# A change to a kernel

A Trainium2 kernel in raw Bass. Each change is traced through the code before it is run; then its result is given, and at the end why.

## The inputs

From the reference program:

~~~python
D_MODEL = 1024
BATCH = 1
SEQ = 1024
DEPTH = 1
DEC_BATCH = 8
DEC_SEQ = 4
PAST_LEN = 1024
PAGE_SIZE = 128
HEAD_DIM = 64
MIX_W = D_MODEL
ATT_W = MIX_W // 2
SB_HEADS = ATT_W // HEAD_DIM
SB_BIAS_INIT = -7.0
CONV_CH = MIX_W - ATT_W
CONV_WIDTH = 31
IN_W = 3 * ATT_W + 2 * CONV_CH
Q_BLOCK = 128
N_EXPERTS = 16
N_EXPERT_GROUPS = 4
EXPERTS_PER_GROUP = N_EXPERTS // N_EXPERT_GROUPS
TOP_K = 2
D_EXPERT = D_MODEL // 2
EPS = 1e-6
kernel_name = 'hymba_stickbreak_conformer_moe_step'
_drawn_inputs = setup_inputs
def setup_inputs(seed: int = 0) -> dict:
    key = jax.random.key(seed)
    ks = jax.random.split(key, 32)
    f32 = jnp.float32
    n_pages = PAST_LEN // PAGE_SIZE
    n_used = DEC_BATCH * n_pages
    n_pool = n_used + n_used // 4
    nrm = lambda k, shape, s: jax.random.normal(k, shape, f32) * s
    page_table = jax.random.permutation(ks[5], n_pool)[:n_used].reshape(DEC_BATCH, n_pages).astype(jnp.int32)
    return {
        'x_prompt': nrm(ks[0], (BATCH, SEQ, D_MODEL), 1.0),
        'x_sample': nrm(ks[1], (DEC_BATCH, DEC_SEQ, D_MODEL), 1.0),
        'cache_k': nrm(ks[2], (DEPTH, n_pool, PAGE_SIZE, SB_HEADS, HEAD_DIM), 1.0),
        'cache_v': nrm(ks[3], (DEPTH, n_pool, PAGE_SIZE, SB_HEADS, HEAD_DIM), 1.0),
        'state_conv': nrm(ks[4], (DEPTH, DEC_BATCH, CONV_WIDTH - 1, CONV_CH), 0.5),
        'page_table': page_table,
        'c_prompt': nrm(ks[6], (BATCH, D_MODEL), 1.0),
        'c_sample': nrm(ks[7], (DEC_BATCH, D_MODEL), 1.0),
        'w_ada': nrm(ks[8], (DEPTH, D_MODEL, 6 * D_MODEL), 0.5 * D_MODEL ** -0.5),
        'b_ada': nrm(ks[9], (DEPTH, 6 * D_MODEL), 0.02),
        'norm_mix': 1.0 + nrm(ks[10], (DEPTH, D_MODEL), 0.05),
        'norm_ffn': 1.0 + nrm(ks[11], (DEPTH, D_MODEL), 0.05),
        'w_in': nrm(ks[12], (DEPTH, D_MODEL, IN_W), D_MODEL ** -0.5),
        'q_norm': 1.0 + nrm(ks[13], (DEPTH, HEAD_DIM), 0.05),
        'k_norm': 1.0 + nrm(ks[14], (DEPTH, HEAD_DIM), 0.05),
        'sb_bias': SB_BIAS_INIT + nrm(ks[25], (DEPTH, SB_HEADS), 0.1),
        'conv_w': nrm(ks[15], (DEPTH, CONV_WIDTH, CONV_CH), CONV_WIDTH ** -0.5),
        'conv_b': nrm(ks[16], (DEPTH, CONV_CH), 0.02),
        'conv_ln_g': 1.0 + nrm(ks[17], (DEPTH, CONV_CH), 0.05),
        'conv_ln_b': nrm(ks[18], (DEPTH, CONV_CH), 0.02),
        'w_out': nrm(ks[19], (DEPTH, MIX_W, D_MODEL), MIX_W ** -0.5),
        'w_router': nrm(ks[20], (D_MODEL, N_EXPERTS), D_MODEL ** -0.5),
        'b_router': nrm(ks[21], (N_EXPERTS,), 0.01),
        'w_gate': nrm(ks[22], (DEPTH, N_EXPERTS, D_MODEL, D_EXPERT), D_MODEL ** -0.5),
        'w_up': nrm(ks[23], (DEPTH, N_EXPERTS, D_MODEL, D_EXPERT), D_MODEL ** -0.5),
        'w_down': nrm(ks[24], (DEPTH, N_EXPERTS, D_EXPERT, D_MODEL), D_EXPERT ** -0.5),
    }
def setup_inputs(seed=0):
    import zlib
    import numpy as np
    out = dict(_drawn_inputs(seed))
    spreads = {}
    factors = {'cache_k': 7.533,
     'cache_v': 5.912,
     'q_norm': 8.0,
     'sb_bias': 6.979,
     'conv_b': 5.156,
     'conv_ln_g': 4.128,
     'conv_ln_b': 8.0}
    for name, (base, spread) in spreads.items():
        noise = np.random.default_rng([zlib.crc32(name.encode()), seed]).standard_normal(out[name].shape)
        drawn = base * np.exp(spread * noise) if base else spread * noise
        out[name] = jnp.asarray(drawn.astype(out[name].dtype))
    for name, factor in factors.items():
        out[name] = (out[name] * factor).astype(out[name].dtype)
    return out
~~~

## The kernel

This version passes the check below. Parts that the changes do not touch are left out, as marked.

~~~python
from contextlib import ExitStack
import concourse.bass as bass
from concourse import mybir
F32 = mybir.dt.float32
BF16 = mybir.dt.bfloat16
I32 = mybir.dt.int32
ALU = mybir.AluOpType
ACT = mybir.ActivationFunctionType
AX_X = mybir.AxisListType.X
P = 128
EPS = 1e-6
NEG = -1.0e30
class Chain:
    def __init__(self, eng, sem):
        self.eng, self.sem, self.n = eng, sem, 0
    def put(self, ins):
        self.n += 1
        ins.then_inc(self.sem, 1)
    def wait(self, back=0):
        if self.n - back > 0:
            self.eng.wait_ge(self.sem, self.n - back)
    def reset(self):
        self.wait()
        self.eng.sem_clear(self.sem)
        self.n = 0
def decoder_step(nc, x_prompt, x_sample, cache_k, cache_v, state_conv, page_table, c_prompt, c_sample,
                 w_ada, b_ada, norm_mix, norm_ffn, w_in, q_norm, k_norm, sb_bias, conv_w, conv_b, conv_ln_g,
                 conv_ln_b, w_out, w_router, b_router, w_gate, w_up, w_down,
                 y_prompt, y_sample, new_k_prompt, new_v_prompt, new_conv_prompt,
                 new_k_sample, new_v_sample, new_conv_sample):
    SEQ, D = x_prompt.shape[1:]
# ... lines 32 to 37 left out
    CW, CC = conv_w.shape[1:]
    TAIL = CW - 1
    E, _, F = w_gate.shape[1:]
    EG = 4
    EPG = E // EG
    KD = D // P
# ... lines 44 to 47 left out
    NCH = CC // P
    NCHUNK = w_in.shape[2] // 512
    NADA = w_ada.shape[2] // D
    UR = P // 2
    MU = (2 * TOK + E * (UR - 1)) // UR
    UNITS_GROUP = (2 * TOK + E // EG * (UR - 1)) // UR
    MP = UNITS_GROUP + UNITS_GROUP % 2
    MT = MP + 4
    MB = MU // 2
    NC = MT + MB
    assert MB <= MP and UR <= NC and TOK // UR + 1 <= NC
    KF = F // P
    assert AW == 512 and CC == 512 and D == 1024 and PAGE == P and NS == 32 and F == 512
# ... lines 61 to 75 left out
    def rows_of(vec, parts, reps=1, width=None, offset=0):
        width = width or vec.shape[-1]
        return bass.AP(vec.tensor, vec.offset + offset, [[0, parts], [0, reps], [1, width]])
    ctx = ExitStack()
    with ctx:
        def sb(name, shape, dt=F32):
            return ctx.enter_context(nc.sbuf_tensor(name, shape, dt))
        def sem(name):
            return ctx.enter_context(nc.semaphore(name))
        big = sb("big", [P, 24576])
        mid = sb("mid", [P, 8192])
        low = sb("low", [P, 9400])
        cvT = sb("cvT", [P, NCH, TOK])
# ... lines 89 to 93 left out
        before = sb("before", [P, P], BF16)
# ... lines 95 to 100 left out
        cw = sb("cw", [P, NCH, 36])
# ... lines 102 to 112 left out
        idx = sb("idx", [P, MT, NIDX], I32)
        w_slot = sb("w_slot", [P, MT])
# ... lines 115 to 120 left out
        pass_exp = sb("pass_exp", [P, 2 * MT], I32)
# ... lines 122 to 137 left out
        NEB = 2
# ... lines 139 to 141 left out
        ex_col = sb("ex_col", [P, NEB], I32)
        eo_col = sb("eo_col", [P, NEB], I32)
        ew_slot = sb("ew_slot", [P, NEB])
# ... lines 145 to 150 left out
        bank = ctx.enter_context(nc.psum_tensor("bank", [P, 8, 512], F32))
# ... lines 152 to 176 left out
        glu_x = low[:, 0:NCH * GX].rearrange("p (c n) -> p c n", c=NCH)
        SX = TAIL + DS
        G0 = NCH * GX
        glu_s = low[:, G0:G0 + NCH * DB * SX].rearrange("p (c b n) -> p c b n", c=NCH, b=DB)
        B0 = G0 + NCH * DB * SX
        NLBUF = 3
        ada_late_sb = low[:, B0:B0 + NLBUF * D].rearrange("p (s n) -> p s n", s=NLBUF)
        modT = low[:, B0 + NLBUF * D:B0 + NLBUF * D + 4 * P].rearrange("p (w c n) -> p w c n", w=2, c=2)
        grow = low[:, B0 + NLBUF * D + 4 * P:B0 + NLBUF * D + 4 * P + AC]
        early_row = low[0:1, B0:B0 + 3 * D]
        ln_a = big[:, 15368:17416].rearrange("p (c n) -> p c n", c=NCH)
        ln_b = big[:, 12288:14336].rearrange("p (c n) -> p c n", c=NCH)
# ... lines 189 to 210 left out
        assert S0 + 1560 + P <= O0
# ... lines 212 to 218 left out
        v_pg = low[:, B0:B0 + NPG * AW].rearrange("p (g n) -> p g n", g=NPG)
# ... lines 220 to 224 left out
        assert 20008 + 2 * P <= O0 and NT * E <= 2 * P
        x1 = low[:, 0:3 * D].rearrange("p (t n) -> p t n", t=3)
        h2 = [low[:, 3 * D:4 * D], low[:, B0 + 3 * D:B0 + 4 * D]]
        mod2 = low[:, B0:B0 + 3 * D].rearrange("p (w n) -> p w n", w=3)
        gffn = h2[1]
        mod2_s = low[:, G0:G0 + 3 * AC].rearrange("p (w n) -> p w n", w=3)
        gffn_s = low[:, G0 + 3 * AC:G0 + 4 * AC]
        assert G0 >= 4 * D and G0 + 4 * AC <= B0 and B0 + 4 * D <= 9400
# ... lines 233 to 249 left out
        r_cmp = small(2 * MT * E)
        r_nt, r_end, r_from = small(E), small(E), small(E)
        r_gu, r_gm, r_half, r_cut, r_shift = small(EG), small(1), small(1), small(1), small(1)
        r_te, r_bu = small(2 * MT), small(MB)
        r_zero, r_ze = small(2, E), small(2)
        r_units = small(1)
        r_au = small(MT)
        r_slot, r_row, r_unit, r_up, r_w = (small(2 * NT) for _ in range(5))
        r_tok, r_far, r_smp, r_t2 = (small(MT) for _ in range(4))
        assert R0[0] <= 8192
# ... lines 260 to 280 left out
        b_unit = early(NBT, NEB)
        b_tok, b_far = early(NEB), early(NEB)
        assert EB0[0] <= 16384
# ... lines 284 to 288 left out
        b_id = early(NBT, 2, NEB, dt=BF16)
        b_at32 = early(NBT, P)
        b_tw = early(NBT, NEB)
# ... lines 292 to 297 left out
        assert EB0[0] <= 17416
        GONE = 32768.0
        at_row = low[:, 4 * D:4 * D + NT * UR].bitcast(BF16).rearrange("p (a n) -> p a n", n=UR)
        T0 = 4 * D + NT * UR
        tile_id = low[:, T0:T0 + NT * 3 * NC].bitcast(BF16).rearrange("p (a w n) -> p a w n", w=3, n=NC)
        T1 = T0 + NT * 3 * NC
        at_row32 = low[:, T1:T1 + 2 * NT * UR].rearrange("p (a n) -> p a n", n=UR)
        tile_w = low[:, T1 + 2 * NT * UR:T1 + 2 * NT * (UR + NC)].rearrange("p (a n) -> p a n", n=NC)
        assert T1 + 2 * NT * (UR + NC) <= 9400
        wts = big[:, :].rearrange("p (s n) -> p s n", s=2)
        wg_sb = wts[:, :, 0:4096].rearrange("p s (k n) -> p s k n", k=KD)
# ... lines 309 to 311 left out
        xe = big[:, 12288:12288 + NEB * D].rearrange("p (s n) -> p s n", s=NEB)
        xeT = big[:, 14336:14336 + NEB * D].rearrange("p (s k n) -> p s k n", s=NEB, k=KD)
        acte = xt[:, :, F:2 * F]
        acteT = cv_flat[:, 0:NEB * F].rearrange("p (s k n) -> p s k n", s=NEB, k=KF)
        ye = cv_flat[:, NEB * F:NEB * F + NEB * D].rearrange("p (s n) -> p s n", s=NEB)
        xg = mid[:, 0:2048].rearrange("p (s n) -> p s n", s=2)
        xgT = mid[:, 2048:4096].rearrange("p (s k n) -> p s k n", s=2, k=KD)
# ... lines 319 to 324 stand in the diff
        names = ("c_in const_in pool_const c_sig c_silu cT_ps cT_sb st_ps st_sb ada_used rows_done late_used "
                 "late_rows mod1_in modT_ps modT_sb qkw_in "
                 "x_sq x_var x_rstd h_ready hT_ps hT_sb mm_chunk sg_done glu_done qk_sq qk_var qk_rstd qk_scaled "
                 "qk_done v_done post_ps glu_sb q_sb k_sb qkT_st conv_st "
# ... lines 329 to 331 left out
                 "tok_ready col_ready exp_ready tiles_ready "
                 "xg_ps xgT_sb xgT_hi g_mm u_mm g_sig g_act act_done aT_ps aT_sb y_mm y_done x1_st "
                 "v_in dve_c pool_c").split()
        S = {n: sem(n) for n in names}
        first = ("x_sq x_var x_rstd h_ready hT_ps hT_sb mm_chunk sg_done glu_done qk_sq qk_var qk_rstd qk_scaled "
                 "qk_done v_done post_ps glu_sb q_sb").split()
        third = ("ln_mean ln_cent ln_sq ln_var ln_dv ln_std ln_norm ln_sig ln_done mod2_in mix_mm x1_tmp x1_done "
                 "x2_sq x2_var x2_rstd h2_done h2_ps").split()
        S |= {n: S[m] for n, m in zip(third, first, strict=True)}
        routing = {"z_ready": ("s_scan", DB), "mask_ready": ("s_a", DB), "rank_ready": ("s_at", DB),
                   "part_ready": ("s_keep", 2 * DB), "hot_ready": ("s_at_sb", 2 * DB),
                   "row32_ready": ("s_o_all", DB), "slots_done": ("s_o_ps", DB)}
# ... lines 344 to 351 left out
        N0 = {n: counted.get(m, NT) for n, m in zip(third, first, strict=True)}
        N0 |= {n: n0 for n, (_, n0) in (routing | merging).items()}
        ada_in = [sem(f"ada_in{i}") for i in range(NEARLY)]
        late_in = [sem(f"late_in{i}") for i in range(NLBUF)]
        brow_in = [sem(f"brow_in{i}") for i in range(2)]
        rows_stored = [sem(f"rows_stored{i}") for i in range(2)]
        x_in = [sem(f"x_in{i}") for i in range(2)]
        kv_st = [sem(f"kv_st{i}") for i in range(2)]
        stage_in = [sem(f"stage_in{i}") for i in range(2)]
# ... lines 361 to 371 left out
        e_w_in, E_W0 = ada_in[0:3], 16 + 16 * DB
        EARLY = 16
        x1_st, X1_ST0 = (S["x1_st"], S["qkw_in"], S["mod1_in"]), (16, 0, 32)
        K0 = 16
        w_in_in = [sem(f"w_in_in{i}") for i in range(NCHUNK)] + [S["w_attn_in"], S["w_conv_in"], S["x1_st"]]
        h2_stored = [sem(f"h2_stored{i}") for i in range(2)]
        wg_in = [sem(f"wg_in{i}") for i in range(2)]
        wu_in = [sem(f"wu_in{i}") for i in range(2)]
        wd_in = [sem(f"wd_in{i}") for i in range(2)]
        xg_in = [sem(f"xg_in{i}") for i in range(2)]
        xb_in = [sem(f"xb_in{i}") for i in range(2)]
        xb_smp_in = [sem(f"xb_smp_in{i}") for i in range(2)]
        smp_st = [sem(f"smp_st{i}") for i in range(2)]
        grow_in = [sem(f"grow_in{i}") for i in range(2)]
        out_st = [sem(f"out_st{i}") for i in range(2)]
# ... lines 387 to 403 left out
        def settle(eng):
            eng.sem_inc(settled, 1)
# ... lines 406 to 416 left out
        assert NTP == 8 and NPG == 8 and DB == 8 and CYCLES == 2 * DB and KS == 2 * PAGE
# ... lines 418 to 423 left out
        assert all([SUB[3 * c + i][0] for i in range(3)] == [2 * c, 2 * c, 2 * c + 1] for c in range(CYCLES))
# ... lines 425 to 441 left out
        def _(sp):
# ... lines 443 to 448 left out
            def load_bias(w):
                sp.dma_start(brow[:, w % 2, :], bass.AP(b_ada.tensor, w * D, [[AC, 4], [0, NS], [1, AC]]))\
# ... lines 451 to 486 left out
            const(taps_in[0:CW, :], conv_w[0])
            const(taps_in[CW:CW + 1, :], conv_b)
            const(taps_in[CW + 1:CW + 2, :], conv_ln_g)
            const(taps_in[CW + 2:CW + 3, :], conv_ln_b)
# ... lines 491 to 494 left out
            const(bb[:, :], bass.AP(sb_bias.tensor, 0, [[0, P], [1, H]]))
            for j in range(4):
                const(bs[NS * j:NS * (j + 1), :], bass.AP(sb_bias.tensor, 0, [[1, H], [0, DS], [1, 1]]))
            const(pt[:, :], page_table.rearrange("b g -> (b g)").rearrange("(a n) -> a n", a=1))
            const(wr[:, :, :], w_router.rearrange("(k p) e -> p k e", p=P))
            const(br[:, :], bass.AP(b_router.tensor, 0, [[0, P], [1, E]]))
            const(qkw[:, 0, :], bass.AP(q_norm.tensor, 0, [[0, P], [1, HD]]))
            const(qkw[:, 1, :], bass.AP(k_norm.tensor, 0, [[0, P], [1, HD]]))
            assert n_const[0] == 16 * N_CONST
# ... lines 504 to 538 left out
            def store_sample():
# ... lines 540 to 544 left out
                for j in range(4):
                    sp.dma_start(bass.AP(new_conv_sample.tensor, (TAIL - DS) * CC + j * P,
# ... lines 547 to 553 left out
            def pages_of(b):
                return [sp.value_load(pt[0:1, bass.ds(b * NPG + g, 1)], min_val=0, max_val=NPOOL - 1) for g in range(NPG)]
            def load_keys(b, pages):
                for g in range(NPG):
                    sp.wait_ge(S["kt_ps"], 8 * b + g + 1)
                    sp.dma_start(k_pg[g], ck[bass.ds(pages[g], 1), :, :].rearrange("a p n -> (a p) n"))\
                        .then_inc(k_in[g], 16)
            def load_values(b, pages):
                sp.wait_ge(S["s_pv"], b + 1)
                for g in range(NPG):
                    sp.dma_start(v_pg[:, g, :], cv[bass.ds(pages[g], 1), :, :].rearrange("a p n -> (a p) n"))\
                        .then_inc(S["v_in"], 16)
                sp.wait_ge(kv_st[0], 32 * 5)
                sp.dma_start(v_new, vs_out[bass.ds(b * DS, DS), :]).then_inc(S["v_in"], 16)
            for t in range(NT):
# ... lines 569 to 574 left out
                loads = [None if m is None or m + NLBUF >= NLATE * KD else m + NLBUF for m in after]
                if loads[0] is not None:
# ... lines 577 to 586 left out
                for m in loads[1:]:
                    if m is not None:
# ... lines 589 to 631 left out
            for w in range(3):
                base = ((2, 4, 3)[w] - 2) * NS * D
                sp.dma_start(mod2[:, w, :], bass.AP(mods_d.tensor, base, [[0, P], [1, D]])).then_inc(S["mod2_in"], 16)
            sp.dma_start(gffn, bass.AP(norm_ffn.tensor, 0, [[0, P], [1, D]])).then_inc(S["mod2_in"], 16)
            sp.wait_ge(S["ln_sum"], N0["ln_sum"] + 2)
            for w in range(3):
                base = ((2, 4, 3)[w] - 2) * NS * D
                for j in range(4):
                    sp.dma_start(mod2_s[NS * j:NS * (j + 1), w, :],
                                 bass.AP(mods_d.tensor, base + D + AC * j, [[D, DB], [0, DS], [1, AC]]))\
                        .then_inc(S["mod2_in"], 16)
            sp.dma_start(gffn_s, bass.AP(norm_ffn.tensor, 0, [[AC, 4], [0, NS], [1, AC]])).then_inc(S["mod2_in"], 16)
            def load_early_expert(ws):
                for w in ws:
                    sp.dma_start((wg_sb, wu_sb, wd_sb)[w][:, 0, :, :],
                                 (w_gate, w_up, w_down)[w][0, bass.ds(chosen, 1), :, :].rearrange("a (k p) n -> p (a k) n", p=P))\
# ... lines 648 to 666 left out
            sp.dma_start(gate_row[:, 0, :], bass.AP(g2_d.tensor, 0, [[0, P], [1, D]])).then_inc(S["e_grow_in"], 16)
            sp.wait_ge(S["tiles_ready"], 1)
            def pass_experts(held, first, n):
                return [[sp.value_load(held[0:1, bass.ds(2 * (first + d) + x, 1)], min_val=0, max_val=E - 1)
                         for x in range(2)] for d in range(n)]
            def load_w(w_sb, w_d, arrived, new, held):
                for x in range(2):
                    src = w_d[0, bass.ds(new[x], 1), :, :].rearrange("a (k p) n -> p (a k) n", p=P)
                    if held[x] is None:
                        sp.dma_start(w_sb[:, x, :, :], src).then_inc(arrived[x], 16)
                    else:
                        sp.dma_start(w_sb[:, x, :, :], src, cond=new[x] != held[x]).then_inc(arrived[x], 16)
            e0, = pass_experts(zero_exp, 0, 1)
            held = sp.value_load(early_exp[0:1, 0:1], min_val=0, max_val=E - 1)
            for landed in e_w_in:
                sp.wait_ge(landed, E_W0 + 16)
            sp.wait_ge(S["e_gu"], N0["e_gu"] + 2 * NEB)
            load_w(wg_sb, w_gate, wg_in, e0, (held, None))
            load_w(wu_sb, w_up, wu_in, e0, (held, None))
            sp.dma_start(wd_sb[:, 1, :, :], w_down[0, bass.ds(e0[1], 1), :, :].rearrange("a (k p) n -> p (a k) n", p=P))\
                .then_inc(wd_in[1], 16)
            sp.wait_ge(S["tiles_ready"], 2)
            e1, e2 = pass_experts(first_exp, 1, 2)
# ... lines 690 to 711 stand in the diff
                    refill(2 * i + 1 + d, *e[d:d + 3])
            for x in range(2):
                for landed, last in ((wg_in, 48), (wu_in, 32), (wd_in, 32)):
                    sp.wait_ge(landed[x], 32 * pairs_used + last)
                    settle(sp)
        @block.gpsimd
        def _(pool):
# ... lines 719 to 731 left out
            for m in (identf, identb):
                ins = pool.affine_select(out=m[:, :], in_=m[:, :], compare_op=ALU.not_equal, fill=1.0, base=0,
                                         pattern=[[-1, P]], channel_multiplier=1)
                if m is identf:
# ... lines 736 to 742 left out
            for v, base, step in ((ramp_i[:, 0:NC], 0, 1), (ramp_i[:, NC:NC + EG], EG, -1),
# ... lines 744 to 748 left out
                                  (ramp_i[:, NC + EG + E + NCAP + 2 * NT + NG:], MT, 1)):
                pool.iota(v, pattern=[[step, v.shape[1]]], base=base, channel_multiplier=0)
# ... lines 751 to 788 left out
            t_smp = cv_tmp.rearrange("p (c b n) -> p c b n", c=NCH, b=DB)
            def per_channel(k):
                return cw[:, :, k:k + 1].unsqueeze(3).broadcast_to([P, NCH, DB, DS])
            c.put(pool.tensor_tensor(y_smp, glu_s[:, :, :, 0:DS], per_channel(0), ALU.mult))
            for tap in range(1, CW):
                c.put(pool.tensor_tensor(t_smp, glu_s[:, :, :, tap:tap + DS], per_channel(tap), ALU.mult))
# ... lines 795 to 797 left out
            c.put(pool.tensor_tensor(y_smp, y_smp, per_channel(CW), ALU.add))
# ... lines 799 to 819 left out
            def rows_at(col):
                return bass.IndirectOffsetOnAxis(ap=col, axis=0)
            for t in range(NT):
                pool.wait_ge(S["x2_var"], N0["x2_var"] + t + 1)
                pool.tensor_tensor(st[:, 2:3], st[:, 0:1], mhalf[:, 0:1], ALU.pow).then_inc(S["x2_rstd"], 1)
                if t == NBT + 1:
# ... lines 826 to 829 left out
                    for s in range(NEB):
# ... lines 831 to 840 left out
            for s in range(NEB):
# ... lines 842 to 847 left out
            def gather_x(t, s, cols):
                pool.tensor_copy(x_col[:, s:s + 1], idx[:, bass.ds(t, 1), 0]).then_inc(S["col_ready"], 1)
# ... lines 850 to 853 left out
            def gather_out(t, s, cols, nth, before=None):
                pool.tensor_copy(o_col[:, s, :], idx[:, bass.ds(t, 1), 1:].rearrange("p a n -> p (a n)"))\
                    .then_inc(S["col_ready"], 1)
                pool.wait_ge(S["col_ready"], cols)
                if before is not None:
# ... lines 859 to 864 left out
                if before is not None:
                    pool.wait_ge(out_st[1 - s], before + EARLY)
                pool.wait_ge(xb_smp_in[s], nth)
# ... lines 868 to 877 left out
            for s in range(NEB):
# ... lines 879 to 882 left out
            for s in range(NEB):
                pool.wait_ge(out_st[s], EARLY)
            gather_out(0, 0, 1, 16)
            pool.wait_ge(S["xg_ps"], 1)
            gather_x(2, 0, 2)
            def step(t, d, nth):
                pool.wait_ge(S["xg_ps"], t + 2)
                settle(pool)
                gather_x(t + 3, 1 - d, 2 * t + 3)
                pool.wait_ge(S["y_done"], t + 2)
                settle(pool)
                scatter_out(d)
                gather_out(t + 1, 1 - d, 2 * t + 4, 16 * nth + 16 * d, 16 * nth)
            pool.wait_ge(S["tiles_ready"], 3)
            pairs_used = pool.value_load(n_pairs[0:1, 0:1], min_val=1, max_val=MP // 2 - 1)
            step(0, 0, 1)
            with pool.Fori(0, MP // 2) as i, pool.If(i < pairs_used):
                step(2 * i + 1, 1, i + 1)
                step(2 * i + 2, 0, i + 2)
# ... lines 902 to 912 left out
        def _(act):
# ... lines 914 to 947 left out
            def evac_taps():
                act.wait_ge(S["st_ps"], 1)
                nc.scalar.activation(cw[:, :, 0:CW + 3],
                                     bank[:, 7, 0:NCH * 64].rearrange("p (k n) -> p k n", k=NCH)[:, :, 0:CW + 3],
# ... lines 952 to 954 left out
            def evac_state(j):
                act.wait_ge(S["st_ps"], j + 2)
                for ch in range(NCH):
                    nc.scalar.activation(
                        glu_s[:, ch, 4 * j:4 * j + 4, 0:TAIL],
                        bank[:, 7, ch * 120:(ch + 1) * 120].rearrange("p (b n) -> p b n", b=4),
                        ACT.Copy).then_inc(S["st_sb"], 1)
            def evac_post(t):
                if t < NTP:
                    act.wait_ge(S["post_ps"], 3 * t + 1)
                    nc.scalar.activation(glu_x[:, :, TAIL + t * P:TAIL + (t + 1) * P],
                                         bank[:, 7, :].rearrange("p (k n) -> p k n", k=NCH), ACT.Copy)\
# ... lines 967 to 978 left out
                else:
                    act.wait_ge(S["post_ps"], 3 * t + 3)
                    nc.scalar.activation(glu_s[:, :, :, TAIL:],
                                         bank[:, 7, 0:P].rearrange("p (c b n) -> p c b n", c=NCH, b=DB),
# ... lines 983 to 1138 left out
            def ln_gate(j):
# ... lines 1140 to 1143 left out
                for ch in range(NCH):
                    nc.scalar.activation(ln_b[:, ch, 0:n], cvT[:, ch, c0:c0 + n], ACT.Sigmoid,
                                         scale=cw[:, ch, CW + 1:CW + 2], bias=cw[:, ch, CW + 2:CW + 3])\
                        .then_inc(S["ln_sig"], 1)
# ... lines 1148 to 1226 left out
            act.wait_ge(S["xg_ps"], 1)
# ... lines 1228 to 1230 left out
            act.wait_ge(S["tiles_ready"], 3)
# ... lines 1232 to 1237 left out
            def step(t, d):
                act.wait_ge(S["xg_ps"], t + 2)
                turned_lo(1 - d)
                turned_act(t, d)
                act.wait_ge(S["g_mm"], t + 2)
                gate_sigmoid(1 - d)
# ... lines 1244 to 1255 left out
        def _(pe):
# ... lines 1257 to 1312 left out
            def turn_post(t):
# ... lines 1314 to 1317 left out
                if t < 2:
                    pe.wait_ge(S["st_sb"], 1 + 2 * NCH * t)
# ... lines 1320 to 1364 left out
            def turn_state(j):
                if j == 0:
                    pe.wait_ge(S["glu_sb"], 1)
                else:
                    pe.wait_ge(S["st_sb"], 1 + NCH)
# ... lines 1370 to 1393 left out
            for t in range(1, NTP):
                s = t % 2
                pe.wait_ge(S["hT_sb"], 2 * t + 2)
                for n, (cc, freed) in enumerate(zip(CHUNKS, ("glu_done", "glu_done", "qk_scaled", "qk_scaled",
# ... lines 1398 to 1418 left out
                    if late_chunk(t, n) is not None:
# ... lines 1420 to 1426 left out
            pe.sem_inc(S["kt_ps"], 8)
            pe.sem_inc(S["s_pv"], 1)
# ... lines 1429 to 1647 left out
            def early_slots():
                pe.wait_ge(S["e_hot"], N0["e_hot"] + 1)
                for t in range(NBT):
                    pe.matmul(bank[:, 7, 128:128 + 2 * NEB].rearrange("p (w n) -> p w n", w=2), b_at[:, t, :], b_id[:, t, :, :],
                              start=(t == 0), stop=(t == NBT - 1))
                pe.wait_ge(S["e_hot32"], N0["e_hot32"] + 1)
                for t in range(NBT):
                    mm = pe.matmul(bank[:, 7, 160:160 + NEB], b_at32[:, t, :], b_tw[:, t, :],
# ... lines 1656 to 1664 left out
            def early_gate_or_up(s, w, k0, k1):
                if w == 0 and k0 == 0:
                    pe.wait_ge(S["e_xsb"], N0["e_xsb"] + 2 * s + 2)
                if w == 1 and s == 1 and k0 == 0:
                    pe.wait_ge(S["h2T_sb"], 2 * NT)
                if k0 == 0:
                    pe.wait_ge(e_w_in[w], E_W0 + 16)
                for k in range(k0, k1):
                    mm = pe.matmul(bank[:, (EG_BANK, EU_BANK)[w][s], :], xeT[:, s, k, :], (wg_sb, wu_sb)[w][:, 0, k, :],
                                   start=(k == 0), stop=(k == KD - 1))
                if k1 == KD:
                    mm.then_inc(S["e_gu"], 1)
            def early_turn_act(s):
                pe.wait_ge(S["e_act"], N0["e_act"] + NEB + s + 1)
# ... lines 1679 to 1725 left out
            early_turn(1)
            router_strips(NTP - 2)
            early_gate_or_up(0, 0, 0, KD // 2)
            row_sum()
# ... lines 1730 to 1744 stand in the diff
            pe.matmul(ranks, identb[:, :], shift_used.rearrange("p t e -> p (t e)"), start=True, stop=False)
            pe.matmul(ranks[:, 0:NBT * E], identb[:, :], shift_gone.rearrange("p t e -> p (t e)"), start=False, stop=False)
            pe.matmul(ranks, before[:, :], r_maskb, start=False, stop=False)
            for t in range(NT):
# ... lines 1749 to 1752 left out
            pe.sem_inc(S["y_mm"], 4)
            def to_slots(out, rows, cols, split):
                for a in range(2 * NT):
                    n = cols(a).shape[-1]
                    for half, c0, c1 in ((slice(0, UR), 0, split), (slice(UR, P), split, n)):
                        mm = pe.matmul(out[half, :, 0:c1 - c0], rows[:, a, :], cols(a)[:, :, c0:c1],
                                       start=(a == 0), stop=(a == 2 * NT - 1))
                mm.then_inc(S["slots_done"], 1)
            early_gate_or_up(1, 1, 0, 6)
            early_turn_act(0)
            early_gate_or_up(1, 1, 6, KD)
# ... lines 1764 to 1770 left out
            early_down(1, 0)
            early_down(1, 1)
            def turn_x(s):
                for k in range(KD):
# ... lines 1775 to 1786 stand in the diff
            def turn_act(s):
                for k in range(KF):
                    mm = pe.transpose(bank[:, 4, k * P:(k + 1) * P], act_t[:, s, k * P:(k + 1) * P], identf[:, :])
                mm.then_inc(S["aT_ps"], 1)
            def down(s, w):
                for k in range(KF):
                    for x in range(2):
                        half = slice(UR * x, UR * (x + 1))
                        mm = pe.matmul(bank[half, 6 + w, :], actT[:, s, k, half], wd_sb[:, x, k, w * 512:(w + 1) * 512],
# ... lines 1796 to 1801 left out
            pe.wait_ge(S["e_asb"], N0["e_asb"] + NEB)
# ... lines 1803 to 1805 left out
            to_slots(bank[:, 3, 0:MT].unsqueeze(1), at_row32, lambda a: tile_w[:, a, :].unsqueeze(1), MT)
            pe.wait_ge(S["hot_ready"], N0["hot_ready"] + 3)
            pe.wait_ge(S["part_ready"], N0["part_ready"] + 1)
            to_slots(bank[:, 2, 0:2 * MT].rearrange("p (w n) -> p w n", w=2), at_row, lambda a: tile_id[:, a, 0:2, :], MT)
            pe.wait_ge(S["xgT_sb"], 1)
            pe.wait_ge(S["xgT_hi"], 1)
            pe.wait_ge(S["e_done"], N0["e_done"] + NEB)
            arrived(wg_in, 16)
# ... lines 1814 to 1820 stand in the diff
                turn_x(1 - d)
                gate_or_up(d, 1, KD // 2, KD)
                pe.wait_ge(S["xgT_sb"], t + 2)
# ... lines 1824 to 1839 stand in the diff
            last = 2 * pairs_used + 1
            arrived(wu_in, 16 * last + 16)
            def last_up(hf, k0, k1):
                f = slice(F // 2 * hf, F // 2 * (hf + 1))
                for k in range(k0, k1):
                    for x in range(2):
                        half = slice(UR * x, UR * (x + 1))
                        mm = pe.matmul(bank[half, LAST_UP[hf], f], xgT[:, 1, k, half], wu_sb[:, x, k, f],
                                       start=(k == 0), stop=(k == KD - 1))
                if k1 == KD:
# ... lines 1850 to 1854 left out
            def last_down(hf, w):
                for k in (2 * hf, 2 * hf + 1):
                    for x in range(2):
                        half = slice(UR * x, UR * (x + 1))
                        mm = pe.matmul(bank[half, 6 + w, :], actT[:, 1, k, half], wd_sb[:, x, k, w * 512:(w + 1) * 512],
# ... lines 1860 to 1878 left out
        def _(dve):
# ... lines 1880 to 1911 left out
            def early_rows(hf):
                half = slice(P * hf, P * hf + P)
                dve.wait_ge(S["ada_used"], 2 * KD * (hf + 1))
                dve.wait_ge(S["grow_sb"], N0["grow_sb"] + 1)
                c.put(V.tensor_copy(mrow[:, 0, half], bank[:, 5 * hf, 0:P]))
                V.scalar_tensor_tensor(mrow[:, 1, half], bank[:, 5 * hf, P:2 * P], 1.0, grow[:, half], ALU.add, ALU.mult)\
# ... lines 1918 to 1925 left out
            def conv_taps(pair, chs, t0, t1):
# ... lines 1927 to 1929 left out
                for tap in range(t0, t1):
                    for ch in chs:
                        out = cvT[:, ch, n0:n0 + 2 * P]
                        src = glu_x[:, ch, n0 + tap:n0 + tap + 2 * P]
                        if tap == 0:
                            c.put(V.tensor_scalar(out, src, cw[:, ch, 0:1], cw[:, ch, CW:CW + 1], ALU.mult, ALU.add))
                        else:
                            c.wait(back=len(chs) - 1)
                            c.put(V.scalar_tensor_tensor(out, src, cw[:, ch, tap:tap + 1], out, ALU.mult, ALU.add))
            LATE_TAP, LATE_FROM = 26, 9
            def conv_part(t, part):
                j = t - 2
                if 0 <= j < NTP - 2:
                    if j == 0 and part == 0:
                        dve.wait_ge(S["st_sb"], 1 + 2 * NCH)
                    chs = (0, 1) if j % 2 == 0 else (2, 3)
                    conv_taps(j // 2, chs, (0, 16, 20, LATE_TAP)[part], (16, 20, LATE_TAP if t == NTP - 1 else CW, CW)[part])
# ... lines 1947 to 2022 left out
            dve.sem_inc(S["qbd_done"], 1)
# ... lines 2024 to 2070 left out
            def conv_tap(tap):
                n0 = SEQ - 2 * P
                for ch in range(NCH):
                    out, x = cvT[:, ch, n0:SEQ], glu_x[:, ch, n0 + tap:SEQ + tap]
                    if tap == 0:
                        c.put(V.tensor_scalar(out, x, cw[:, ch, 0:1], cw[:, ch, CW:CW + 1], ALU.mult, ALU.add))
                    else:
                        c.wait(back=NCH - 1)
                        c.put(V.scalar_tensor_tensor(out, x, cw[:, ch, tap:tap + 1], out, ALU.mult, ALU.add))
            def ln_center(j, in_bank):
# ... lines 2081 to 2083 left out
                V.tensor_tensor(y, y, bank[:, in_bank, 0:n].unsqueeze(1).broadcast_to([P, NCH, n]), ALU.subtract)\
# ... lines 2085 to 2091 left out
            assert TAPS_BY[-1] == CW - 5
            for cy in range(CYCLES):
# ... lines 2094 to 2108 left out
                if LATE_FROM <= cy < LATE_FROM + CW - LATE_TAP:
                    tap = LATE_TAP + cy - LATE_FROM
                    conv_taps(NTP // 2 - 2, (2, 3), tap, tap + 1)
                for tap in range(TAPS_BY[cy], TAPS_BY[cy + 1]):
                    conv_tap(tap)
                if cy == CYCLES - 2:
                    ln_center(0, TURN_BANK["m", 0])
            evac_o_s(DB - 1)
            def ln_swish(j):
# ... lines 2118 to 2125 stand in the diff
                V.tensor_tensor(y, y, ln_b[:, :, 0:n], ALU.mult).then_inc(S["ln_done"], 1)
            def ln_eps(j):
                n, m = LN_BLOCKS[j][0][1], len(LN_BLOCKS[j])
                dve.wait_ge(S["ln_var"], N0["ln_var"] + j + 1)
# ... lines 2130 to 2135 left out
            def ln_scale(j):
# ... lines 2137 to 2139 left out
                V.tensor_tensor(y, y, bank[:, 7, 0:n].unsqueeze(1).broadcast_to([P, NCH, n]), ALU.mult)\
                    .then_inc(S["ln_norm"], 1)
            conv_tap(CW - 5)
            ln_eps(0)
# ... lines 2144 to 2155 stand in the diff
            c.reset()
            c.put(V.tensor_copy(ramp[:, :], ramp_i[:, :]))
            c.put(V.tensor_copy(row_no[:, :], row_no_i[:, :]))
            c.put(V.tensor_scalar(e_parts_i[:, 0, :], row_no_i[:, 0:E], EPG.bit_length() - 1, None, ALU.arith_shift_right))
# ... lines 2160 to 2166 left out
            c.put(V.memset(pass_exp[:, :], E - 1))
# ... lines 2168 to 2267 left out
            def early_places():
                rank = bank[:, 7, 0:NBT * E].rearrange("p (t e) -> p t e", e=E)
                c.put(V.tensor_scalar(b_used, b_top, float(NEB * P), -1.0, ALU.min, ALU.mult))
# ... lines 2271 to 2280 left out
                c.put(V.tensor_scalar(b_taken, b_pos, float(NEB * P), GONE, ALU.is_lt, ALU.mult))
# ... lines 2282 to 2287 left out
                c.put(V.tensor_tensor(b_id[:, :, 1, :], b_unit, col(tile_1[:, 0:NBT], NEB), ALU.mult))
                c.put(V.tensor_tensor(b_tw, b_unit, col(b_we, NEB), ALU.mult))
                c.wait()
                dve.sem_inc(S["e_hot"], 1)
            def early_rows_of_slots():
                dve.wait_ge(S["e_slots"], N0["e_slots"] + 1)
                ids = bank[:, 7, 128:128 + 2 * NEB].rearrange("p (w n) -> p w n", w=2)
                c.put(V.tensor_copy(ew_slot[:, :], bank[:, 7, 160:160 + NEB]))
# ... lines 2296 to 2298 left out
                op(V.tensor_scalar(b_row[:, 0:NEB], b_tok, -float(P), 0.0, ALU.add, ALU.max))
                c.put(V.tensor_copy(ex_col[:, :], b_row[:, 0:NEB]))
# ... lines 2301 to 2303 left out
                dve.sem_inc(S["e_col"], 1)
# ... lines 2305 to 2323 left out
            def early_weigh(s):
                dve.wait_ge(S["e_gu"], N0["e_gu"] + NEB + s + 1)
                dve.wait_ge(S["e_act"], N0["e_act"] + NEB)
                V.scalar_tensor_tensor(acte[:, s, :], bank[:, EU_BANK[s], :], ew_slot[:, s:s + 1], acte[:, s, :],
                                       ALU.mult, ALU.mult).then_inc(S["e_act"], 1)
            def early_combine(s):
                dve.wait_ge(S["e_y"], N0["e_y"] + 2 * s + 2)
                dve.wait_ge(xb_in[s], EARLY)
                dve.wait_ge(S["e_grow_in"], N0["e_grow_in"] + 16)
                for h in range(2):
                    half = slice(512 * h, 512 * (h + 1))
                    c.put(V.tensor_tensor(ye[:, s, half], bank[:, EY_BANK[s] + h, :], gate_row[:, 0, half], ALU.mult))
                c.wait()
                V.tensor_tensor(ye[:, s, :], ye[:, s, :], xb[:, s, :], ALU.add).then_inc(S["e_done"], 1)
            merged(0)
            for t in range(NT):
# ... lines 2340 to 2347 left out
                if t == NBT + 1:
                    early_rows_of_slots()
                    ln_swish(2)
                    expert_order()
                for j, at in LN_AT.items():
# ... lines 2353 to 2361 left out
                    if t == at + 2 and j == 1:
                        ln_swish(j)
# ... lines 2364 to 2407 left out
            for j in range(NEB):
# ... lines 2409 to 2446 left out
            c.put(V.tensor_scalar(r_shift, r_cut, -1.0, float(MT), ALU.mult, ALU.add))
# ... lines 2448 to 2460 left out
            V.tensor_copy(zero_exp[:, :], r_ze).then_inc(S["tiles_ready"], 1)
            c.put(V.tensor_tensor(r_row, r_row, off_row[:, :], ALU.add))
            def experts_of(n, held):
                ends = r_cmp[:, 0:2 * n * E].rearrange("p (x t e) -> p x t e", x=2, e=E)
                for x, unit in ((0, r_au), (1, r_bu)):
                    m = min(n, unit.shape[1])
                    c.wait(back=2)
                    c.put(V.tensor_tensor(ends[:, x, 0:m], row(r_end, m, E),
                                          unit[:, 0:m].unsqueeze(2).broadcast_to([P, m, E]), ALU.is_le))
                c.wait()
                m = min(n, MB)
                exps = r_te[:, 0:2 * n].rearrange("p (x t) -> p x t", x=2)
                held = held[:, :].rearrange("p (t x) -> p t x", x=2)
                for x, m in ((0, n), (1, min(n, MB))):
                    c.put(V.tensor_tensor(ends[:, x, 0:m], ends[:, x, 0:m], row(x_step[:, :], m, E), ALU.mult))
                c.wait()
                for x, m in ((0, n), (1, min(n, MB))):
                    c.put(V.tensor_reduce(exps[:, x, 0:m], ends[:, x, 0:m], AX_X, ALU.add))
                c.wait()
                for x, m in ((0, n), (1, min(n, MB))):
                    c.put(V.tensor_scalar(exps[:, x, 0:m], exps[:, x, 0:m], x_first[:, :], None, ALU.add))
                c.wait()
                for x, m in ((0, n), (1, min(n, MB))):
                    c.put(V.tensor_copy(held[:, 0:m, x], exps[:, x, 0:m]))
                c.wait()
# ... lines 2486 to 2494 left out
            dve.sem_inc(S["hot_ready"], 1)
            V.tensor_tensor(tile_id[:, :, 2, :], *by_token(unit_no, NC), ALU.is_equal).then_inc(S["eq_ready"], 1)
            early_weigh(1)
            dve.wait_ge(S["slots_done"], N0["slots_done"] + 1)
# ... lines 2499 to 2503 left out
            dve.sem_inc(S["tok_ready"], 1)
# ... lines 2505 to 2511 left out
            dve.sem_inc(S["hot_ready"], 1)
# ... lines 2513 to 2516 left out
            c.put(V.tensor_scalar(r_au, unit_no[:, 0:MT], r_half, None, ALU.min))
            c.wait()
            experts_of(NFIRST, first_exp)
            dve.sem_inc(S["tiles_ready"], 1)
            op(V.tensor_tensor(tile_id[:, :, 1, :], tile_id[:, :, 2, :],
                               tile_1.unsqueeze(2).broadcast_to([P, 2 * NT, NC]), ALU.mult))
            dve.sem_inc(S["hot_ready"], 1)
            op(V.tensor_scalar(r_te[:, 0:MP // 2 - 1], unit_no[:, 2:MP].rearrange("p (i s) -> p i s", s=2)[:, :, 0], r_cut,
# ... lines 2525 to 2542 stand in the diff
            for half, n in ((slice(0, UR), MT), (slice(UR, P), MB)):
                c.wait(back=1)
                c.put(V.scalar_tensor_tensor(r_tok[half, 0:n], bank[half, 2, MT:MT + n], float(P), r_tok[half, 0:n],
                                             ALU.mult, ALU.add))
# ... lines 2547 to 2560 left out
            c.put(V.tensor_copy(idx[:, :, 2], r_t2))
            c.wait()
            op(V.tensor_scalar(idx[:, :, 3], idx[:, :, 2], DS.bit_length() - 1, None, ALU.arith_shift_right))
            op(V.tensor_copy(r_t2, idx[:, :, 3]))
# ... lines 2565 to 2570 stand in the diff
            c.reset()
            def gate_swish(s):
                V.tensor_tensor(act_t[:, s, :], act_t[:, s, :], bank[:, 2 * s, :], ALU.mult).then_inc(S["g_act"], 1)
            dve.wait_ge(S["g_sig"], 1)
            gate_swish(0)
            def weigh_act(t, d):
# ... lines 2577 to 2579 left out
                w = w_slot[:, bass.ds(t, 1)]
                V.scalar_tensor_tensor(act_t[:, d, :], bank[:, 2 * d + 1, :], w, act_t[:, d, :], ALU.mult, ALU.mult)\
                    .then_inc(S["act_done"], 1)
            def combine(t, d, nth):
                dve.wait_ge(S["y_mm"], 2 * t + 6)
                dve.wait_ge(xb_in[d], EARLY + 16 * nth)
                dve.wait_ge(grow_in[d], 16 * nth)
                for h in range(2):
                    half = slice(512 * h, 512 * (h + 1))
                    c.put(V.tensor_tensor(y_t[:, d, half], bank[:, 6 + h, :], gate_row[:, d, half], ALU.mult))
                c.wait()
                V.tensor_tensor(y_t[:, d, :], y_t[:, d, :], xb[:, d, :], ALU.add).then_inc(S["y_done"], 1)
            def step(t, d, nth):
                dve.wait_ge(S["xg_ps"], t + 2)
                turned_hi(1 - d)
                weigh_act(t, d)
                dve.wait_ge(S["g_sig"], t + 2)
                gate_swish(1 - d)
                combine(t, d, nth)
            step(0, 0, 1)
            c.reset()
            with dve.Fori(0, MP // 2) as i, dve.If(i < pairs_used):
                step(2 * i + 1, 1, i + 1)
                step(2 * i + 2, 0, i + 2)
# ... lines 2604 to 2606 left out
            for hf in range(2):
                dve.wait_ge(S["u_mm"], last + 1 + hf)
                settle(dve)
                f = slice(F // 2 * hf, F // 2 * (hf + 1))
                V.scalar_tensor_tensor(act_t[:, 1, f], bank[:, LAST_UP[hf], f], w_slot[:, bass.ds(last, 1)], act_t[:, 1, f],
# ... lines 2612 to 2614 left out
            for h in range(2):
                half = slice(512 * h, 512 * (h + 1))
                dve.wait_ge(S["y_mm"], 2 * last + 5 + h)
                c.put(V.tensor_tensor(y_t[:, 1, half], bank[:, 6 + h, :], gate_row[:, 1, half], ALU.mult))
                c.wait()
                V.tensor_tensor(y_t[:, 1, half], y_t[:, 1, half], xb[:, 1, half], ALU.add).then_inc(S["y_done"], 1)
_INS = ['x_prompt', 'x_sample', 'cache_k', 'cache_v', 'state_conv', 'page_table', 'c_prompt', 'c_sample', 'w_ada',
        'b_ada', 'norm_mix', 'norm_ffn', 'w_in', 'q_norm', 'k_norm', 'sb_bias', 'conv_w', 'conv_b', 'conv_ln_g',
        'conv_ln_b', 'w_out', 'w_router', 'b_router', 'w_gate', 'w_up', 'w_down']
# ... lines 2624 to 2646 left out
~~~

## The check

Each version is built for the chip and then run in the instruction-level simulator with its race detector on. The run must end, and the outputs must be finite and agree with the reference within bounds. A version can fail by a data race, a semaphore race, a deadlock, NaN or inf, wrong values, a read of memory that it has not written, or a refusal by the build. The simulator fills memory that was never written with NaN and refuses most reads of bytes that still belong to an earlier tile.

## Change 1, to the kernel above

~~~diff
--- before.py
+++ after.py
@@ -319,6 +319,9 @@
         act_t = xt[:, :, 0:F]
         actT = mid[:, 5120:6144].rearrange("p (s k n) -> p s k n", s=2, k=KF)
         y_t = mid[:, 6144:8192].rearrange("p (s n) -> p s n", s=2)
+        SP0 = 9400 - KD * F
+        wg_next = low[:, SP0:].rearrange("p (k n) -> p k n", k=KD)
+        assert SP0 >= 4 * D
         gate_row = low[:, 0:2 * D].rearrange("p (s n) -> p s n", s=2)
         xb = low[:, 2 * D:4 * D].rearrange("p (s n) -> p s n", s=2)
         settled = sem("settled")
@@ -690,22 +693,26 @@
             sp.wait_ge(S["e_y"], N0["e_y"] + 2 * NEB)
             sp.dma_start(wd_sb[:, 0, :, :], w_down[0, bass.ds(e0[0], 1), :, :].rearrange("a (k p) n -> p (a k) n", p=P),
                          cond=e0[0] != held).then_inc(wd_in[0], 16)
+            sp.wait_ge(S["slots_done"], N0["slots_done"] + 3)
+            sp.dma_start(wg_next, w_gate[0, bass.ds(e1[1], 1), :, :].rearrange("a (k p) n -> p (a k) n", p=P)).then_inc(wg_in[1], 16)
             sp.wait_ge(S["g_mm"], 1)
             settle(sp)
-            load_w(wg_sb, w_gate, wg_in, e1, e0)
+            sp.dma_start(wg_sb[:, 0, :, :], w_gate[0, bass.ds(e1[0], 1), :, :].rearrange("a (k p) n -> p (a k) n", p=P),
+                         cond=e1[0] != e0[0]).then_inc(wg_in[0], 16)
             sp.wait_ge(S["tiles_ready"], 3)
             pairs_used = sp.value_load(n_pairs[0:1, 0:1], min_val=1, max_val=MP // 2 - 1)
-            def refill(t, now, nxt, then):
+            def refill(t, now, nxt, then, gates=None):
                 sp.wait_ge(S["u_mm"], t + 1)
                 settle(sp)
                 load_w(wu_sb, w_up, wu_in, nxt, now)
                 sp.wait_ge(S["g_mm"], t + 2)
                 settle(sp)
-                load_w(wg_sb, w_gate, wg_in, then, nxt)
+                load_w(wg_sb, w_gate, wg_in, then, gates or nxt)
                 sp.wait_ge(S["y_mm"], 2 * t + 6)
                 settle(sp)
                 load_w(wd_sb, w_down, wd_in, nxt, now)
-            refill(0, e0, e1, e2)
+            refill(0, e0, e1, e2, (e1[0], e0[1]))
+            sp.wait_ge(S["tiles_ready"], 4)
             with sp.Fori(0, MP // 2) as i, sp.If(i < pairs_used):
                 e = pass_experts(pass_exp, 2 * i + 1, 4)
                 for d in range(2):
@@ -1730,15 +1737,15 @@
             route(NTP - 1)
             router_sum(NTP - 2)
             early_gate_or_up(0, 0, KD // 2, KD)
-            early_gate_or_up(1, 0, 0, 3)
+            early_gate_or_up(1, 0, 0, 1)
             route(NTP)
             router_strips(NTP - 1)
-            early_gate_or_up(1, 0, 3, 4)
+            early_gate_or_up(1, 0, 1, 4)
             router_sum(NTP - 1)
             router_strips(NTP)
-            early_gate_or_up(1, 0, 4, 5)
+            early_gate_or_up(1, 0, 4, 7)
             router_sum(NTP)
-            early_gate_or_up(1, 0, 5, KD)
+            early_gate_or_up(1, 0, 7, KD)
             early_gate_or_up(0, 1, 0, KD)
             pe.wait_ge(S["mask_ready"], N0["mask_ready"] + 2)
             ranks = bank[:, 0, 0:(NT + 1) * E]
@@ -1775,12 +1782,13 @@
                     mm = pe.transpose(bank[:, 4 + k // 4, (k % 4) * P:(k % 4 + 1) * P],
                                       xg[:, s, k * P:(k + 1) * P], identf[:, :])
                 mm.then_inc(S["xg_ps"], 1)
-            def gate_or_up(s, w, k0, k1):
+            def gate_or_up(s, w, k0, k1, held=None):
                 w_sb = (wg_sb, wu_sb)[w]
+                held = held or (w_sb[:, 0, :, :], w_sb[:, 1, :, :])
                 for k in range(k0, k1):
                     for x in range(2):
                         half = slice(UR * x, UR * (x + 1))
-                        mm = pe.matmul(bank[half, 2 * s + w, :], xgT[:, s, k, half], w_sb[:, x, k, :],
+                        mm = pe.matmul(bank[half, 2 * s + w, :], xgT[:, s, k, half], held[x][:, k, :],
                                        start=(k == 0), stop=(k == KD - 1))
                 if k1 == KD:
                     mm.then_inc(S[("g_mm", "u_mm")[w]], 1)
@@ -1814,7 +1822,7 @@
             gate_or_up(0, 0, 0, KD)
             pe.wait_ge(S["tiles_ready"], 3)
             pairs_used = pe.value_load(n_pairs[0:1, 0:1], min_val=1, max_val=MP // 2 - 1)
-            def step(t, d, nth):
+            def step(t, d, nth, gates=None):
                 arrived(wu_in, 16 * t + 16)
                 gate_or_up(d, 1, 0, KD // 2)
                 pe.wait_ge(xg_in[1 - d], EARLY + 16 * nth + 16 * d)
@@ -1824,16 +1832,16 @@
                 pe.wait_ge(S["xgT_hi"], t + 2)
                 pe.wait_ge(S["act_done"], t + 1)
                 arrived(wg_in, 16 * t + 32)
-                gate_or_up(1 - d, 0, 0, KD // 2)
+                gate_or_up(1 - d, 0, 0, KD // 2, gates)
                 pe.wait_ge(S["act_done"], t + 2)
                 turn_act(d)
-                gate_or_up(1 - d, 0, KD // 2, KD)
+                gate_or_up(1 - d, 0, KD // 2, KD, gates)
                 pe.wait_ge(S["aT_sb"], t + 1)
                 pe.wait_ge(S["y_done"], t + 1)
                 arrived(wd_in, 16 * t + 16)
                 down(d, 0)
                 down(d, 1)
-            step(0, 0, 1)
+            step(0, 0, 1, (wg_sb[:, 0, :, :], wg_next))
             with pe.Fori(0, MP // 2) as i, pe.If(i < pairs_used):
                 step(2 * i + 1, 1, i + 1)
                 step(2 * i + 2, 0, i + 2)
@@ -2118,8 +2126,8 @@
                 c0, n = LN_COLS[j]
                 y = cvT[:, :, c0:c0 + n]
                 dve.wait_ge(S["ln_norm"], N0["ln_norm"] + j + 1)
-                dve.wait_ge(S["ln_sig"], N0["ln_sig"] + NCH * (j + 1))
                 for ch in range(NCH):
+                    dve.wait_ge(S["ln_sig"], N0["ln_sig"] + NCH * j + ch + 1)
                     c.put(V.tensor_scalar(cvT[:, ch, c0:c0 + n], cvT[:, ch, c0:c0 + n], cw[:, ch, CW + 1:CW + 2],
                                           cw[:, ch, CW + 2:CW + 3], ALU.mult, ALU.add))
                 c.wait()
@@ -2144,12 +2152,11 @@
             ln_diag(0)
             conv_tap(CW - 4)
             ln_scale(0)
+            ln_swish(0)
             dve.wait_ge(S["mod2_in"], N0["mod2_in"] + 16 * 17)
             for m2, g in ((mod2, gffn), (mod2_s, gffn_s)):
                 c.put(V.scalar_tensor_tensor(m2[:, 1, :], m2[:, 1, :], 1.0, g, ALU.add, ALU.mult))
-            conv_tap(CW - 3)
-            ln_swish(0)
-            for tap in range(CW - 2, CW):
+            for tap in range(CW - 3, CW):
                 conv_tap(tap)
             c.wait()
             dve.sem_inc(S["conv_done"], 1)
@@ -2525,18 +2532,17 @@
                                None, ALU.is_lt))
             op(V.tensor_reduce(r_half, r_te[:, 0:MP // 2 - 1], AX_X, ALU.add))
             op(V.tensor_copy(n_pairs[:, :], r_half))
-            experts_of(MT, pass_exp)
             dve.sem_inc(S["tiles_ready"], 1)
-            for j in range(NEB):
-                early_combine(j)
             def turned_hi(s):
                 V.tensor_copy(xgT[:, s, 4:8, :], bank[:, 5, :].rearrange("p (k n) -> p k n", k=4))\
                     .then_inc(S["xgT_hi"], 1)
+            for j in range(NEB):
+                early_combine(j)
+            dve.wait_ge(S["xg_ps"], 1)
+            turned_hi(0)
             dve.wait_ge(S["slots_done"], N0["slots_done"] + 2)
             c.put(V.tensor_copy(w_slot[0:UR, :], bank[0:UR, 3, 0:MT]))
             c.put(V.tensor_copy(w_slot[UR:, 0:MB], bank[UR:, 3, 0:MB]))
-            dve.wait_ge(S["xg_ps"], 1)
-            turned_hi(0)
             dve.wait_ge(S["slots_done"], N0["slots_done"] + 3)
             for half, n in ((slice(0, UR), MT), (slice(UR, P), MB)):
                 c.put(V.tensor_copy(r_tok[half, 0:n], bank[half, 2, 0:n]))
@@ -2565,6 +2571,8 @@
             op(V.scalar_tensor_tensor(r_t2, r_t2, 1.0, r_smp, ALU.add, ALU.mult))
             op(V.tensor_copy(idx[:, :, 3], r_t2))
             dve.sem_inc(S["tok_ready"], 1)
+            experts_of(MT, pass_exp)
+            dve.sem_inc(S["tiles_ready"], 1)
             pairs_used = dve.value_load(n_pairs[0:1, 0:1], min_val=1, max_val=MP // 2 - 1)
             dve.sem_inc(S["act_done"], 1)
             dve.sem_inc(S["y_done"], 1)
~~~

### Trace

1. Hunks in order:
 - Allocation adds `SP0 = 9400 - KD * F` and `wg_next`, a view of `low`, with an assert.
 - `sp`: waits `slots_done` at N0+3, loads `wg_next` with `wg_in[1]`+16, then slot 0 alone after `g_mm`. `refill` gains `gates`, and `tiles_ready` 4 is awaited before the Fori.
 - PE: `early_gate_or_up(1, 0, ...)` is cut at 1, 4, 7 instead of 3, 4, 5.
 - PE: `gate_or_up` and `step` take other weight views.
 - DVE: `ln_swish` waits `ln_sig` per channel. `ln_swish(0)` moves ahead of the `mod2_in` wait and `conv_tap(CW-3)`.
 - DVE: `turned_hi(0)` moves before the `slots_done` N0+2 wait. `experts_of(MT, pass_exp)` moves to the end with a fourth `tiles_ready`.

2. Sizes. KD = 8, F = 512, so `SP0` = 5304 and the view is columns 5304 to 9400, shape [128, 8, 512]. The assert 5304 >= 4096 holds, and `gate_row` and `xb` (0 to 4096) stay clear. TOK = 1056, giving MU = 3120//64 = 48, UNITS_GROUP = 2364//64 = 36, MP = 36, MT = 40, MB = 24, NC = 64, NT = 9. `at_row` is 4096 to 4672, `tile_id` 4672 to 6400, `at_row32` 6400 to 7552, `tile_w` 7552 to 8704. `wg_next` therefore overlays most of `tile_id` and all of the last two.

3. Does the load overwrite live routing tables? PE issues `to_slots` three times. Two are printed (`tile_w`, then `tile_id[:, a, 0:2]`), and the DVE wait for N0+1 shows an earlier one. Each ends with `mm.then_inc(S["slots_done"], 1)`. The Trainium skill's TensorE page says MATMULs complete in program order, so N0+3 means all PE reads are over. Before the third call PE waits `hot_ready` N0+3 and `part_ready` N0+1, which follow the DVE products and the other producer. The printed new wait `sp.wait_ge(S["slots_done"], N0["slots_done"] + 3)` closes these reads.

4. What of the older tenants? With glu_x of width GX (not printed) B0 is not exactly computable here, but `B0 + 4 * D <= 9400` puts `h2[1]` below 9400 and `tile_w` overlaps that neighbourhood already. If GX is SEQ+TAIL = 1054, G0 = 4216, B0 = 4216 + 4*8*34 = 5304, and `h2[1]` is 8376 to 9400. `tile_w` (to 8704) then already overwrote part of `h2[1]`, so its writer had to follow the store of `h2[1]`; PE's third `to_slots` follows that writer. The wait lines themselves are left out, and nothing printed contradicts the chain.

5. Semaphore counts on `wg_in[1]`. First `load_w(wg_sb, w_gate, wg_in, e0, (held, None))` adds 16 to each of `wg_in[0]` and `wg_in[1]`; call the second load L1. PE consumes this with `arrived(wg_in, 16)` before `gate_or_up(0, 0, 0, KD)`. Step 0 then uses `arrived(wg_in, 32)`. Before the change, the second +16 was issued only after `sp.wait_ge(S["g_mm"], 1)`. That increment comes from the gate matmuls behind `arrived(wg_in, 16)`, so L1 was landed and its wait passed before a second DMA could count.

6. After the change, the `wg_next` load (L2) is issued after `tiles_ready` 2, `e_y` at N0+2*NEB, and `slots_done` N0+3, and before `g_mm` 1. Does any of these imply that L1 has landed? `tiles_ready` comes from DVE routing. `e_y` comes from early down products, whose weights use `e_w_in`. `slots_done` N0+3 comes from PE before the printed `arrived(wg_in, 16)`. Nothing printed on `sp` between L1 and L2 waits for `wg_in[1]`. The stretch from the first `load_w` to L2 is fully printed, the diff continuing at line 690.

7. Can PE's wait for 16 then be met by L2? L1 and L2 are both in flight on `wg_in[1]`. The Trainium skill's DMA page says that each participating engine adds its part on its own, that completion is not FIFO per issuing engine, and that two DMAs in flight sharing one semaphore let a wait pass before the first has fully landed. For example 9 increments of L1 and 7 of L2 make 16, while `wg_sb[:, 1]` still lacks bytes of `w_gate[e0[1]]`. `gate_or_up(0, 0, 0, KD)` reads exactly those through the default `held`. Common queue issue order is no remedy. The wait `wg_in[1] >= 16` can be met by different increments, so this is a semaphore race, with an unordered read of `wg_sb[:, 1]` behind it.

8. Does a different PE wait rescue it? `xgT_sb`, `xgT_hi` and `e_done` stand between; they concern gathered rows and early experts, not this weight. Lines 1796 to 1801 and 1803 to 1805 are left out, so an earlier wait there cannot be excluded from print, but the wait with value 16 is the printed one after `to_slots`. `wg_in[0]` is sound, because its second load still follows `g_mm` 1.

9. Weight bookkeeping. Step 0 reads `(wg_sb[:, 0], wg_next)` for e1. Slot 1 still holds e0[1], so `refill(0, e0, e1, e2, (e1[0], e0[1]))` compares e2[1] with what is truly there. Its reload comes after `g_mm` 2. Trip i = 0 compares `e` from `pass_exp` as before, and middle and last trips use only `wg_sb`. Values are consistent.

10. `pass_exp`. DVE now signals `tiles_ready` three times and a fourth after `experts_of`, and `sp` waits 4 before the Fori reads. The waits for 3 on PE, ACT and Pool concern `n_pairs`, whose copy precedes the third increment through `op`. `r_te` is rewritten inside `experts_of` after its use for `r_half`. Whether lines 2547 to 2560 reuse `r_au` or `r_cmp` is left out.

11. `turned_hi(0)` earlier: it needs `xg_ps` 1, from a `turn_x(0)` that is in omitted lines. The PE tail after the third `to_slots` is printed up to `pe.wait_ge(S["xgT_sb"], 1)` and contains no turn, so the turn is issued earlier, before the printed slot products. No cycle shows: DVE's three `hot_ready` increments precede its wait.

12. `ln_swish`: at j = 0 the waits are N0+1 to N0+4, matching ACT's per-channel `.then_inc(S["ln_sig"], 1)`. Each channel reads its own `cvT` after its sigmoid, and the product comes after N0+4. `conv_tap(CW-3)` then runs behind the swish's `c.wait()`, with only the two `mod2` products newer, so `c.wait(back=NCH-1)` still covers the earlier tap. The early-gate split keeps k contiguous: 0-1, 1-4, 4-7, 7-8.

13. Weighing: layout, counts at rest and the moved routing hold on the printed lines. The one fault is the count 16 on `wg_in[1]`, shared by two unordered DMAs on every schedule, because no printed line orders L2 behind L1's arrival or behind PE's wait. The forecast is a semaphore race reported at that wait; a pass would need the detector to accept two loads on one queue as ordered.

Verdict before the run: it fails with a semaphore race (chance of passing: 14 in 100).

### Result

The version failed with a semaphore race.

~~~text
SemaphoreRace: SP (I-803) increments semaphore 216:wg_in1 from 16 to 32 and is not ordered after PE (I-7007)'s wait for it >= 16, which can be met by SP (I-755) (incremented it to 16) and also by this update: on hardware the wait may pass after either.
~~~

## Trying a fix

Step 7 found this fault. SP I-755 is its L1 (0 to 16), SP I-803 its L2 (16 to 32), and PE I-7007 the `arrived(wg_in, 16)` wait on 216:wg_in1. A repair can order L2 after L1's increments; one SP wait keeps the early load.

~~~diff
--- before.py
+++ after.py
@@ -695,4 +695,5 @@
                          cond=e0[0] != held).then_inc(wd_in[0], 16)
             sp.wait_ge(S["slots_done"], N0["slots_done"] + 3)
+            sp.wait_ge(wg_in[1], 16)
             sp.dma_start(wg_next, w_gate[0, bass.ds(e1[1], 1), :, :].rearrange("a (k p) n -> p (a k) n", p=P)).then_inc(wg_in[1], 16)
             sp.wait_ge(S["g_mm"], 1)
~~~

The second increment becomes ordered after all sixteen counts of the first, so 16 can only mean that `wg_sb[:, 1]` has landed. No count changes: 32 and the final 48 stay. L1 depends on nothing behind the new wait, so no deadlock arises. A hidden fault remains possible: `r_cmp` may share left-out columns of `mid` with tiles live during the moved `experts_of`, or an older tenant may still use `low`. That risk is smaller than the chance of passing. Chance of passing: 82 in 100.

The patched version passed the check.

The patched version passed, which confirms that L1's landing suffices as order before L2 and that no deadlock follows; it was not run on a chip. The patch cures the fault and keeps `wg_next`, its load still issued before the `g_mm` wait. It gives up having L1 and L2 in flight together. That the PE wait comes from `arrived(wg_in, 16)` rests on a helper left out. The last wait on `wg_in[1]` is for `32 * pairs_used + 48`, so 48 is not its final count; the patch leaves that wait and every increment as they were. The moved `experts_of` was not tested alone.

## Why change 1 failed

The deciding rule is in the message and agrees with the Trainium skill's DMA page: two DMAs in flight that share a semaphore let a wait pass before the first has landed. In the kernel before the change, the second increment followed `sp.wait_ge(S["g_mm"], 1)`, a count from matmuls behind PE's wait. A chip could therefore read stale gate weights in `wg_sb[:, 1]`; not run there.

The trace in hindsight. The forecast before the first run was right. Steps 5 to 7 decided it. The overlay sums recount: `SP0` is 9400 - 4096 = 5304, and `tile_w` ends at 8704.

Step 4 was wrong that B0 cannot be computed exactly. `glu_x` is written up to column `TAIL + SEQ` = 1054, and `B0 + 4 * D <= 9400` allows GX no more than 1054, so GX is 1054 and B0 is 5304. This does not touch the verdict.

Step 4 still rested on wait lines left out for the older tenants, step 8 on `arrived` and nearby lines left out, step 10 on `op` and lines 2547 to 2560, and step 11 on an unprinted `turn_x(0)`. The failing result settles step 8's doubt: no hidden line ordered the load. The patched version leaves the overlay, the moved `experts_of` and the moved `turned_hi(0)` untouched and passed, so the simulator raised nothing on them.

To carry over. When a load is moved ahead of the wait that used to hold it back, check whether its completion semaphore still has an earlier load in flight whose wait has not been passed. If so, and the consumer waits for the earlier load's count alone, the moved load needs its own semaphore, or it must be ordered after the earlier load's full count or after the consumer's wait.
